# Dilated-attention weighing: two probsT buffers, weigh steps grouped in pairs, and a four-slot ring in PSUM bank 3 with matching evacuation

A Trainium2 kernel in raw Bass, reviewed for correctness before it was run.

## The reference

~~~python
import jax, jax.numpy as jnp
from jax import lax
import numpy as np
D_MODEL = 1024
BATCH = 1
SEQ = 512
DEPTH = 2
MEM_LEN = 256
HEAD_DIM = 64
DIL_HEADS = 6
DIL_PATTERNS = ((128, 1), (512, 4), (2048, 16))
DIL_BLOCK = 128
SGU_GROUPS = 4
SGU_GROUP_DIM = 64
SGU_CHUNK = 128
RET_HEADS = 6
RET_CHUNK = 128
ROPE_BASE = 10000.0
A_WIDTH = DIL_HEADS * HEAD_DIM
B_WIDTH = SGU_GROUPS * SGU_GROUP_DIM
C_WIDTH = RET_HEADS * HEAD_DIM
MIX_WIDTH = A_WIDTH + B_WIDTH + C_WIDTH
IN_SPLITS = (A_WIDTH, A_WIDTH, A_WIDTH, B_WIDTH, B_WIDTH, C_WIDTH, C_WIDTH, C_WIDTH, C_WIDTH)
IN_WIDTH = sum(IN_SPLITS)
X_HEADS = 4
X_HEAD_DIM = D_MODEL // X_HEADS
D_FF = 4 * D_MODEL
N_NORMS = 7
EPS = 1e-6
F32 = jnp.float32
kernel_name = "hybrid_dilated_sgu_retention_block"
def rms_norm(x, g):
    xf = x.astype(F32)
    y = xf * lax.rsqrt(jnp.mean(xf * xf, axis=-1, keepdims=True) + EPS)
    return (y * g.astype(F32)).astype(x.dtype)
def dilated_branch(q, k, v, window, dilation):
    B, S, H, E = q.shape
    L = S // dilation
    span = window // dilation
    assert span <= DIL_BLOCK
    nb = -(-L // DIL_BLOCK)
    Lp = nb * DIL_BLOCK
    def to_sub(t):
        t = t.reshape(B, L, dilation, H, E).transpose(0, 2, 1, 3, 4)
        t = jnp.pad(t, ((0, 0), (0, 0), (0, Lp - L), (0, 0), (0, 0)))
        return t.reshape(B, dilation, nb, DIL_BLOCK, H, E).astype(F32)
    def band(t):
        prev = jnp.pad(t, ((0, 0), (0, 0), (1, 0), (0, 0), (0, 0), (0, 0)))[:, :, :nb]
        return jnp.concatenate([prev, t], axis=3)
    qb = to_sub(q)
    kk = band(to_sub(k))
    vv = band(to_sub(v))
    s = jnp.einsum('brnqhe,brnkhe->brnhqk', qb, kk) * (E ** -0.5)
    qi = jnp.arange(DIL_BLOCK)[:, None] + DIL_BLOCK
    ki = jnp.arange(2 * DIL_BLOCK)[None, :]
    dist = qi - ki
    blk = jnp.arange(nb)[:, None, None]
    valid = (dist >= 0) & (dist <= span) & ((blk * DIL_BLOCK - DIL_BLOCK + ki) >= 0)
    s = jnp.where(valid[:, None], s, -jnp.inf)
    m = jnp.max(s, axis=-1, keepdims=True)
    p = jnp.exp(s - m)
    den = jnp.sum(p, axis=-1)
    den_t = den.transpose(0, 1, 2, 4, 3)
    o = jnp.einsum('brnhqk,brnkhe->brnqhe', p, vv) / den_t[..., None]
    lse = (m[..., 0] + jnp.log(den)).transpose(0, 1, 2, 4, 3)
    def from_sub(t):
        rest = t.shape[4:]
        t = t.reshape((B, dilation, Lp) + rest)[:, :, :L]
        return jnp.swapaxes(t, 1, 2).reshape((B, S) + rest)
    return from_sub(o), from_sub(lse)
def dilated_attention(q, k, v):
    outs, lses = [], []
    for window, dilation in DIL_PATTERNS:
        o, l = dilated_branch(q, k, v, window, dilation)
        outs.append(o)
        lses.append(l)
    w = jax.nn.softmax(jnp.stack(lses, 0), axis=0)
    out = jnp.sum(w[..., None] * jnp.stack(outs, 0), axis=0)
    B, S = out.shape[:2]
    return out.reshape(B, S, A_WIDTH)
def spatial_gating(u, v, w_s, b_s, ln_g, ln_b):
    B, S, _ = u.shape
    u = jax.nn.gelu(u.astype(F32))
    v = jax.nn.gelu(v.astype(F32))
    mu = jnp.mean(v, axis=-1, keepdims=True)
    var = jnp.mean(jnp.square(v - mu), axis=-1, keepdims=True)
    v = (v - mu) * lax.rsqrt(var + EPS) * ln_g.astype(F32) + ln_b.astype(F32)
    v = v.reshape(B, S // SGU_CHUNK, SGU_CHUNK, SGU_GROUPS, SGU_GROUP_DIM)
    w = w_s.astype(F32) * jnp.tril(jnp.ones((SGU_CHUNK, SGU_CHUNK), F32))
    s = jnp.einsum('gij,bnjgc->bnigc', w, v) + b_s.astype(F32).T[None, None, :, :, None]
    return u * s.reshape(B, S, B_WIDTH)
def retention(q, k, v, g, positions):
    B, S, H, E = q.shape
    half = E // 2
    inv = 1.0 / (ROPE_BASE ** jnp.linspace(0.0, 1.0, half, dtype=F32))
    ang = positions.astype(F32)[..., None] * inv
    cos = jnp.cos(ang)[:, :, None, :]
    sin = jnp.sin(ang)[:, :, None, :]
    def rot(t):
        t = t.astype(F32)
        t1, t2 = t[..., :half], t[..., half:]
        return jnp.concatenate([t1 * cos - t2 * sin, t2 * cos + t1 * sin], axis=-1)
    q = rot(q)
    k = rot(k) * (E ** -0.5)
    v = v.astype(F32)
    log_g = jnp.log1p(-jnp.power(2.0, -5.0 - jnp.arange(H, dtype=F32)))
    C = RET_CHUNK
    nc = S // C
    qc = q.reshape(B, nc, C, H, E)
    kc = k.reshape(B, nc, C, H, E)
    vc = v.reshape(B, nc, C, H, E)
    idx = jnp.arange(C, dtype=F32)
    rel = idx[:, None] - idx[None, :]
    decay = jnp.where(rel[None] >= 0,
                      jnp.exp(jnp.maximum(rel, 0.0)[None] * log_g[:, None, None]), 0.0)
    inner = jnp.einsum('bnihe,bnjhe->bnhij', qc, kc) * decay
    y_in = jnp.einsum('bnhij,bnjhe->bnihe', inner, vc)
    k_dec = jnp.exp((C - 1 - idx)[:, None] * log_g[None, :])
    kv = jnp.einsum('bnjhk,bnjhv->nbhkv', kc * k_dec[:, :, None], vc)
    chunk_decay = jnp.exp(C * log_g)[None, :, None, None]
    def step(state, kv_n):
        return chunk_decay * state + kv_n, state
    _, prev = lax.scan(step, jnp.zeros((B, H, E, E), F32), kv)
    prev = prev.transpose(1, 0, 2, 3, 4)
    q_dec = jnp.exp((idx + 1.0)[:, None] * log_g[None, :])
    y_x = jnp.einsum('bnihk,bnhkv->bnihv', qc * q_dec[:, :, None], prev)
    y = (y_in + y_x).reshape(B, S, H, E)
    mu = jnp.mean(y, axis=-1, keepdims=True)
    var = jnp.mean(jnp.square(y - mu), axis=-1, keepdims=True)
    y = (y - mu) * lax.rsqrt(var + EPS)
    return jax.nn.silu(g.astype(F32)) * y.reshape(B, S, H * E)
def memory_attention(h, m, wq, wkv, wo):
    B, S, _ = h.shape
    M = m.shape[1]
    q = (h @ wq).reshape(B, S, X_HEADS, X_HEAD_DIM).astype(F32)
    kv = (m @ wkv).reshape(B, M, 2, X_HEADS, X_HEAD_DIM).astype(F32)
    s = jnp.einsum('bshe,bmhe->bhsm', q, kv[:, :, 0]) * (X_HEAD_DIM ** -0.5)
    p = jax.nn.softmax(s, axis=-1)
    o = jnp.einsum('bhsm,bmhe->bshe', p, kv[:, :, 1]).reshape(B, S, D_MODEL)
    return o.astype(h.dtype) @ wo
def setup_inputs(seed: int = 0) -> dict:
    key = jax.random.key(seed)
    ks = jax.random.split(key, 16)
    nrm = jax.random.normal
    x = nrm(ks[0], (BATCH, SEQ, D_MODEL), F32)
    mem = nrm(ks[1], (BATCH, MEM_LEN, D_MODEL), F32)
    offset = jax.random.randint(ks[2], (BATCH, 1), 0, 4096, dtype=jnp.int32)
    positions = offset + jnp.arange(SEQ, dtype=jnp.int32)[None, :]
    norm_g = 1.0 + 0.02 * nrm(ks[3], (DEPTH, N_NORMS, D_MODEL), F32)
    w_in = nrm(ks[4], (DEPTH, D_MODEL, IN_WIDTH), F32) * D_MODEL ** -0.5
    sgu_w = nrm(ks[5], (DEPTH, SGU_GROUPS, SGU_CHUNK, SGU_CHUNK), F32) * SGU_CHUNK ** -0.5
    sgu_b = 1.0 + 0.01 * nrm(ks[6], (DEPTH, SGU_GROUPS, SGU_CHUNK), F32)
    sgu_ln_g = 1.0 + 0.02 * nrm(ks[7], (DEPTH, B_WIDTH), F32)
    sgu_ln_b = 0.01 * nrm(ks[8], (DEPTH, B_WIDTH), F32)
    w_out = nrm(ks[9], (DEPTH, MIX_WIDTH, D_MODEL), F32) * MIX_WIDTH ** -0.5
    x_wq = nrm(ks[10], (DEPTH, D_MODEL, D_MODEL), F32) * D_MODEL ** -0.5
    x_wkv = nrm(ks[11], (DEPTH, D_MODEL, 2 * D_MODEL), F32) * D_MODEL ** -0.5
    x_wo = nrm(ks[12], (DEPTH, D_MODEL, D_MODEL), F32) * D_MODEL ** -0.5
    w_up = nrm(ks[13], (DEPTH, D_MODEL, D_FF), F32) * D_MODEL ** -0.5
    w_down = nrm(ks[14], (DEPTH, D_FF, D_MODEL), F32) * D_FF ** -0.5
    return {"x": x, "mem": mem, "positions": positions, "norm_g": norm_g,
            "w_in": w_in, "sgu_w": sgu_w, "sgu_b": sgu_b, "sgu_ln_g": sgu_ln_g,
            "sgu_ln_b": sgu_ln_b, "w_out": w_out, "x_wq": x_wq, "x_wkv": x_wkv,
            "x_wo": x_wo, "w_up": w_up, "w_down": w_down}
def reference(x, mem, positions, norm_g, w_in, sgu_w, sgu_b, sgu_ln_g, sgu_ln_b,
              w_out, x_wq, x_wkv, x_wo, w_up, w_down):
    B, S, _ = x.shape
    cuts = [int(c) for c in np.cumsum(IN_SPLITS)[:-1]]
    for l in range(DEPTH):
        g = norm_g[l]
        h = rms_norm(x, g[0])
        z = h @ w_in[l]
        qa, ka, va, ub, vb, qc, kc, vc, gc = jnp.split(z, cuts, axis=-1)
        head = lambda t, n: t.reshape(B, S, n, HEAD_DIM)
        ya = dilated_attention(head(qa, DIL_HEADS), head(ka, DIL_HEADS), head(va, DIL_HEADS))
        yb = spatial_gating(ub, vb, sgu_w[l], sgu_b[l], sgu_ln_g[l], sgu_ln_b[l])
        yc = retention(head(qc, RET_HEADS), head(kc, RET_HEADS), head(vc, RET_HEADS), gc, positions)
        mix = jnp.concatenate([ya, yb, yc], axis=-1).astype(x.dtype)
        x = x + rms_norm(mix @ w_out[l], g[1])
        mem_n = rms_norm(mem, g[6])
        x = x + rms_norm(memory_attention(rms_norm(x, g[2]), mem_n, x_wq[l], x_wkv[l], x_wo[l]), g[3])
        h = rms_norm(x, g[4])
        f = jnp.square(jax.nn.relu(h @ w_up[l])) @ w_down[l]
        x = x + rms_norm(f, g[5])
    return x
_drawn_inputs = setup_inputs
def setup_inputs(seed=0):
    import zlib
    import numpy as np
    out = dict(_drawn_inputs(seed))
    spreads = {}
    factors = {}
    for name, (base, spread) in spreads.items():
        noise = np.random.default_rng([zlib.crc32(name.encode()), seed]).standard_normal(out[name].shape)
        drawn = base * np.exp(spread * noise) if base else spread * noise
        out[name] = __import__('jax').numpy.asarray(drawn.astype(out[name].dtype))
    for name, factor in factors.items():
        out[name] = (out[name] * factor).astype(out[name].dtype)
    return out
~~~

## The kernel before

This version passed the check below.

Parts that the change does not touch are left out, as marked.

~~~python
import itertools
from contextlib import ExitStack
import concourse.bass as bass
import concourse.mybir as mybir
import numpy as np
F32 = mybir.dt.float32
F32R = mybir.dt.float32r
BF16 = mybir.dt.bfloat16
I32 = mybir.dt.int32
ALU = mybir.AluOpType
ACT = mybir.ActivationFunctionType
AX_X = mybir.AxisListType.X
P = 128
DEPTH, S, D, MEM = 2, 512, 1024, 256
HD = 64
NH = 6
PAIRS = NH // 2
G = 4
XH, XD = 4, 256
FF = 4 * D
AW, BW, CW = NH * HD, G * HD, NH * HD
PATTERNS = ((128, 1), (512, 4), (2048, 16))
EPS = 1e-6
ROPE_BASE = 10000.0
HALF = HD // 2
T = S // P
MT = MEM // P
KC = D // P
BK = 4
MASKED = -1e30
A0, U0, C0 = 0, 3 * AW, 3 * AW + 2 * BW
JOBS = [
# ... lines 33 to 51 left out
KB = D // (BK * P)
FIRST_BLOCK = {j[0]: KB * i for i, j in enumerate(JOBS)}
HEAD_BLOCKS = KB * len(JOBS)
GROUPS = 4
UP_BLOCKS = 2 * KB
PRODUCTS = ("m1", "m5", "m6", "m2", "m7", "m3", "m4")
ADD_ORDER = ("m1", "m6", "m7", "m3", "m4")
GROUP_BLOCKS = UP_BLOCKS + len(PRODUCTS)
BLOCKS = HEAD_BLOCKS + GROUPS * GROUP_BLOCKS
RAW_GROUP = UP_BLOCKS + 1
RAWS = HEAD_BLOCKS + GROUPS * RAW_GROUP
ADDS = 2 * len(ADD_ORDER)
ASLOTS = 3
WSLOTS = 2
# ... lines 66 to 86 left out
BRANCH_JOBS = ("out0", "out1", "wo0", "wo1")
TILES_BEFORE = {}
# ... lines 89 to 92 left out
HEAD_TILES = _n
UP_TILES = 8
SPLIT_JOBS = ("qa", "ka")
X_SPLIT_JOBS = ("qx0", "qx1")
VM_SPLIT_JOBS = ("vm0", "vm1")
# ... lines 98 to 117 left out
BANK_USER = bank_users()
# ... lines 119 to 127 left out
STATS = {k: i for i, k in enumerate(stats_order())}
NORMED = {k: i for i, k in enumerate([("n1", t) for t in range(T)] + [("memv", t) for t in range(MT)]
                                     + [("n2", t) for t in range(T)] + [("n3", t) for t in range(T)]
                                     + [("memk", t) for t in range(MT)])}
HALVED = {(e, t): T * i + ((t + T // 2) % T if e == "e3" else t) for i, e in enumerate(("e1", "e2", "e3")) for t in range(T)}
BRANCHED = {(e, t): T * i + t for i, e in enumerate(("e1", "e2", "e3")) for t in range(T)}
GAINED = {(e, half, t): 2 * T * i + T * half + t for i, e in enumerate(("e1", "e2", "e3"))
          for half in range(2) for t in range(T)}
TURNED = {k: i for i, k in enumerate(
    [("n1", t) for t in range(T)] + [("mix", t) for t in range(T)] + [("memv", t) for t in range(MT)]
    + [("n2", t) for t in range(T)] + [("n3", t) for t in range(T)] + [("memk", t) for t in range(MT)])}
PROLOGUE = -1
FILLED = {"n1": "km0", "n2": "vm0"}
MEMORY_JOBS = ("km0", "km1", "vm0", "vm1")
def fill_slots(tiles):
    return [(1, tiles // 2 - 1), (1, tiles - 1), (2, tiles - 1), (3, tiles // 2 - 1)]
FILL_SQUARES = {"n1": {0: (0,), 1: (1,), 2: (2, 3)}, "n2": {0: (0, 1), 1: (2,), 2: (3,)}}
FILL_SLOTS = {"n1": [(2, 1), (2, 3), (3, 1), (3, 3)], "n2": fill_slots(MT)}
FILL_HI = {"n1": {2: (0, 1), 3: (2, 3)}, "n2": {1: (0,), 2: (1,), 3: (2, 3)}}
BLOCK_TILES = [j[5] for j in JOBS for _ in range(KB)] + GROUPS * ([4] * UP_BLOCKS + [2] * len(PRODUCTS))
LAYER_TILES = sum(BLOCK_TILES)
BY_BLOCK = [(kb, t) for kb in range(KB) for t in range(4)]
EARLY_PAIR = [(0, 0), (0, 1), (1, 0), (1, 1), (0, 2), (0, 3), (1, 2), (1, 3)]
def done(b, t=None):
    if b < 0:
        return -sum(BLOCK_TILES[b + 1:]) if b < -1 else 0
    first = FIRST_BLOCK["wo1"]
    if first <= b < first + KB:
        return sum(BLOCK_TILES[:first]) + EARLY_PAIR.index((b - first, T - 1 if t is None else t)) + 1
    return sum(BLOCK_TILES[:b]) + (BLOCK_TILES[b] if t is None else t + 1)
UNITS = T * NH
A_STEPS = UNITS + 3
STEP_BLOCK = FIRST_BLOCK["uv"]
XUNITS = XH // 2 * T
ROUND_LAG = 3
def round_of(r):
    both, i = divmod(r, 2)
    pair, t = divmod(2 * both, T)
    first = pair * BK + 2 * i
    return both, i, slice(first, first + 2), slice(t * P, (t + 2) * P)
def unit_step(b, t):
    j = (b - STEP_BLOCK) * T + t
    pause = (FIRST_BLOCK["qc"] - STEP_BLOCK) * T
    if j < 0 or pause <= j < pause + 2:
        return -1
    return j if j < pause else j - 2
DVE_LINKS = 33
POOL_LINKS = 41
GAIN = {"n1": 0, "e1": 1, "n2": 2, "e2": 3, "n3": 4, "e3": 5, "mem": 6}
GAIN_SLOT = {"n1": 0, "mem": 1, "n2": 0, "n3": 1, "e1": 2, "e2": 2, "e3": 2}
def shape_constants():
    i = np.arange(S)[:, None]
    j = np.arange(S)[None, :]
    count = np.zeros((S, S))
    for window, dilation in PATTERNS:
        count += (i >= j) & ((i - j) % dilation == 0) & (i - j <= window)
    logs = np.where(count > 0, np.log(np.maximum(count, 1)), MASKED).astype(np.float32)
    log_count = np.ascontiguousarray(logs[(T - 1) * P:])
    a = np.arange(P)
    upper = (a[:, None] <= a[None, :]).astype(np.float32)
    gamma = 1.0 - 2.0 ** (-5.0 - np.arange(NH))
    pos = np.arange(S, dtype=np.float64).reshape(T, P).T[:, :, None]
    decay = np.concatenate([gamma ** (pos + 1.0), gamma ** -(pos + 1.0) * HD ** -0.5], axis=2)
    inv = 1.0 / (np.float32(ROPE_BASE) ** np.linspace(0.0, 1.0, HALF, dtype=np.float32))
    return {
# ... lines 193 to 196 left out
        "c_inv": np.tile(inv.astype(np.float32)[None, :], (P, 1)),
    }
TURN = 2.0 * np.pi
# ... lines 200 to 206 left out
TURN_PIECES = turn_pieces()
ARENA_KIB = 68
# ... lines 209 to 212 left out
def trunk(nc, x, mem, positions, norm_g, w_in, sgu_w, sgu_b, sgu_ln_g, sgu_ln_b, w_out,
          x_wq, x_wkv, x_wo, w_up, w_down, c_ident, c_logcount, c_upper, c_decay, c_inv, out):
    weights = {"w_in": w_in, "w_out": w_out, "x_wq": x_wq, "x_wkv": x_wkv, "x_wo": x_wo}
    with ExitStack() as ctx:
        def sb(name, shape, dt=F32):
            return ctx.enter_context(nc.sbuf_tensor(name, shape, dt))
        KIB = 1024
# ... lines 220 to 224 left out
        ctx.enter_context(nc.sbuf_tensor("arena", [P, ARENA_KIB * KIB // 4], F32))
# ... lines 226 to 249 left out
        half_mean = sb("half_mean", [P, T])
        mem_start = -(-nc.sbuf_base // 32) * 32
        ctx.enter_context(nc.sbuf_tensor("mem_room", [P, MT * D + 8], F32))
        mems = nc.alloc_sbuf_tensor_at("mems", [P, MT, D], F32, offset=mem_start)
        sgu_raw = nc.alloc_sbuf_tensor_at("sgu_raw", [P, G, P], F32, offset=mem_start)
        sgu_T = nc.alloc_sbuf_tensor_at("sgu_T", [P, G, P], F32, offset=mem_start + 4 * G * P)
        sgu_bias = sb("sgu_bias", [P, G])
        ln_gain = sb("ln_gain", [P, BW])
# ... lines 258 to 266 left out
        x_rden = sb("x_rden", [P, XUNITS, 2])
        state = sb("state", [P, 2, PAIRS, P])
        x_neg = sb("x_neg", [P, 2, 2])
        x_top = sb("x_top", [P, 2, 2])
        table = sb("table", [P, 1])
        gn_sum = sb("gn_sum", [P, NH])
        gn_mean = sb("gn_mean", [P, NH])
        gn_var = sb("gn_var", [P, NH])
        gn_ve = sb("gn_ve", [P, NH])
        gn_rstd = sb("gn_rstd", [P, NH])
        def part(name, kib, shape, dt=F32):
            return nc.alloc_sbuf_tensor_at(name, shape, dt, offset=arena_start + int(kib * KIB))
        qa_hi = part("qa_hi", 0, [P, PAIRS, S], F32R)
        ka_hi = part("ka_hi", 6, [P, PAIRS, S], F32R)
        qa_lo = part("qa_lo", 48, [P, PAIRS, S], F32R)
        ka_lo = part("ka_lo", 54, [P, PAIRS, S], F32R)
        va = part("va", 12, [P, T, AW])
        vs = part("vs", 18, [P, T, BW])
        qkc = part("qkc", 22, [P, T, 2 * CW])
        vc = part("vc", 34, [P, T, CW])
        probs = part("probs", 40, [P, 2, S])
        probsT = part("probsT", 44, [P, 2, S])
        rot = nc.alloc_sbuf_tensor_at("rot", [P, 3, 2 * NH * HALF], F32, offset=hs_start)
        qkT = part("qkT", 0, [P, 2, CW])
        innerT = part("innerT", 3, [P, NH, P])
        yc = part("yc", 6, [P, T, CW])
        yc2 = part("yc2", 12, [P, CW])
        kmT = part("kmT", 60, [P, KC, MEM])
        vm_hi = part("vm_hi", 8, [P, MT, D], F32R)
        vm_lo = part("vm_lo", 0, [P, MT, D], F32R)
        x_probs = part("x_probs", 16, [P, 2, 512])
        xpT_hi = [part(f"xpT_hi{i}", at, [P, 2 * MT, 2 * P], F32R) for i, at in enumerate((20, 40))]
        xpT_lo = nc.alloc_sbuf_tensor_at("xpT_lo", [P, 2, 2 * MT, 2 * P], F32R, offset=mem_start)
        memT_hi = part("memT_hi", 44, [P, KC, MEM], F32R)
        memT_lo = part("memT_lo", 52, [P, KC, MEM], F32R)
        kmT_lo = part("kmT_lo", 60, [P, KC, MEM], F32R)
        kmT_hi = nc.alloc_sbuf_tensor_at("kmT_hi", [P, KC, MEM], F32R, offset=hs_start)
        qx_hi = part("qx_hi", 24, [P, KC, S], F32R)
        qx_lo = part("qx_lo", 44, [P, KC, S], F32R)
        half_squares = {"e1": part("half_squares", 16, [P, T, 512], BF16),
                        "e3": squares[:].rearrange("p a (b c) -> p (a b) c", c=512)}
        half_squares["e2"] = half_squares["e1"]
        u = part("u", 0, [P, KC, S])
# ... lines 310 to 313 left out
        turns = part("turns", 42, [P, T, HALF])
        w_hs = nc.alloc_sbuf_tensor_at("w_hs", [P, BK, 512], F32, offset=hs_start)
        w_more = part("w_more", 44, [P, 3, BK, 512])
        top, bottom = slice(S // 2, S), slice(0, S // 2)
        a11, a21 = u[:, 0:BK, top], u[:, 0:BK, bottom]
        a12, a22 = u[:, BK:KC, top], u[:, BK:KC, bottom]
        ROWS = {"m1": a11, "m2": a12, "m6": a11, "m5": a5[:], "m7": a21, "m3": a22, "m4": a12}
# ... lines 321 to 324 left out
        proj = ctx.enter_context(nc.psum_tensor("proj", [P, 4, 512], F32))
        work = ctx.enter_context(nc.psum_tensor("work", [P, 4, 512], F32))
        per_layer, start_of = {}, {}
        def counted(name, per, start=0):
            sem = ctx.enter_context(nc.semaphore(name))
# ... lines 330 to 333 left out
        waits_passed = ctx.enter_context(nc.semaphore("waits_passed"))
        first_loaded = ctx.enter_context(nc.semaphore("first_loaded"))
        ident_loaded = ctx.enter_context(nc.semaphore("ident_loaded"))
        mem_first = [ctx.enter_context(nc.semaphore(f"mem_first{t}")) for t in range(MT)]
        w_first = [ctx.enter_context(nc.semaphore(f"w_first{h}")) for h in range(2)]
        w_first_hi = ctx.enter_context(nc.semaphore("w_first_hi"))
        w_first_lo = ctx.enter_context(nc.semaphore("w_first_lo"))
        const_loaded = ctx.enter_context(nc.semaphore("const_loaded"))
        x_loaded = [ctx.enter_context(nc.semaphore(f"x_loaded{t}")) for t in range(T)]
        setup_done = ctx.enter_context(nc.semaphore("setup_done"))
        dve_setup = ctx.enter_context(nc.semaphore("dve_setup"))
        trig_done = ctx.enter_context(nc.semaphore("trig_done"))
        stored = ctx.enter_context(nc.semaphore("stored"))
# ... lines 347 to 361 left out
        mem_summed = ctx.enter_context(nc.semaphore("mem_summed"))
        mem_rooted = ctx.enter_context(nc.semaphore("mem_rooted"))
# ... lines 364 to 552 left out
        def _(pe):
# ... lines 554 to 560 left out
            pe.wait_ge(ident_loaded, 16)
            def three_passes(dst, l_hi, l_lo, r_hi, r_lo, first, last, more=False):
                nc.tensor.matmul(dst, l_hi, r_hi, start=first, stop=False, skip_group_check=more)
                nc.tensor.matmul(dst, l_hi, r_lo, start=False, stop=False, skip_group_check=more)
                return nc.tensor.matmul(dst, l_lo, r_hi, start=False, stop=last, skip_group_check=more)
            def block_tile(b_slot, kb, mode, t, moving, hi, lo, cols, at=0, bank=None):
                for k in range(BK):
                    c = kb * BK + k
                    first, last = c == 0, kb == KB - 1 and k == BK - 1
                    if mode == "tok":
                        r = slice(t * P, (t + 1) * P)
                        mm = three_passes(proj[:, t if bank is None else bank, 0:moving], hi[:, c, r], lo[:, c, r],
                                          w_hi[:, b_slot, k, 0:cols], w_lo[:, b_slot, k, 0:cols], first, last)
                    else:
                        r = slice(t * P, (t + 1) * P)
                        tokens = slice(at, at + moving)
                        mm = three_passes(proj[:, t, tokens], w_hi[:, b_slot, k, r], w_lo[:, b_slot, k, r],
                                          hi[:, c, tokens], lo[:, c, tokens], first, last)
                return mm
            def turn(l, key, src, first=0):
                n = TURNED[key]
                if l is not PROLOGUE:
                    pe.wait_ge(turned_lo, nth(turned_lo, l, 2 * n - 2))
                for half in range(2):
                    for k in range(0 if half else first, BK):
                        c = half * BK + k
                        mm = nc.tensor.transpose(work[:, 2 * (n % 2) + half, k * P:(k + 1) * P],
                                                 src[:, c * P:(c + 1) * P], ident[:])
                    mm.then_inc(turned, 1)
            def turned_in(l, key):
                pe.wait_ge(turned_lo, nth(turned_lo, l, 2 * TURNED[key] + 2))
            def a_scores(l, u):
                t, h = divmod(u, NH)
                p, n = h // 2, max(t + 1, 2) * P
                if u == 0:
                    pe.wait_ge(emptied, nth(emptied, l, TILES_BEFORE["uv"]))
                    pe.wait_ge(qk_lo, nth(qk_lo, l, 2 * PAIRS))
                    pe.wait_ge(turned_lo, nth(turned_lo, l, 2 * TURNED["n1", T - 1] + 2))
                    pe.wait_ge(sgu_ready, nth(sgu_ready, l, 1))
                pe.wait_ge(masked, nth(masked, l, u))
                q = slice(t * P, (t + 1) * P)
                passes = ((qa_hi, ka_hi), (qa_hi, ka_lo), (qa_lo, ka_hi))
                for i, (left, right) in enumerate(passes):
                    for head in range(2):
                        rows = slice(HD * head, HD * (head + 1))
                        mm = nc.tensor.matmul(work[:, head, 0:n], left[rows, p, q], right[rows, p, 0:n],
                                              start=i == 0, stop=i == len(passes) - 1)
                        if i == len(passes) - 1:
                            mm.then_inc(scored, 1)
            def a_turn(l, u):
                pe.wait_ge(p_normed, nth(p_normed, l, u + 1))
                pe.wait_ge(p_copied, nth(p_copied, l, u))
                for j in range(u // NH + 1):
                    mm = nc.tensor.transpose(work[:, 2, j * P:(j + 1) * P], probs[:, u % 2, j * P:(j + 1) * P], ident[:])
                mm.then_inc(p_turned, 1)
            def a_weigh(l, u):
                t, h = divmod(u, NH)
                p = h // 2
                pe.wait_ge(p_copied, nth(p_copied, l, u + 2))
                pe.wait_ge(a_out, nth(a_out, l, t))
                for j in range(t + 1):
                    for head in range(2):
                        mm = nc.tensor.matmul(work[HD * head:HD * (head + 1), 3, p * P:(p + 1) * P],
                                              va[:, j, (h + head) * HD:(h + head + 1) * HD],
                                              probsT[:, head, j * P:(j + 1) * P], start=j == 0, stop=j == t)
                        if j == t:
                            mm.then_inc(weighed, 1)
            def a_step(l, j):
                if j == UNITS + 1:
                    a_turn(l, UNITS - 1)
                if j % 2:
                    return
                if 2 <= j < UNITS + 2:
                    a_turn(l, j - 2)
                if j >= 4:
                    a_weigh(l, j - 4)
                if j < UNITS:
                    a_scores(l, j)
                if 2 <= j < UNITS:
                    a_turn(l, j - 1)
            def sgu_weights(l):
                pe.wait_ge(sgu_loaded, nth(sgu_loaded, l, 64))
                pe.wait_ge(turned_lo, nth(turned_lo, l, 2 * TURNED["n1", T - 1] + 2))
                for g in range(G):
                    mm = nc.tensor.transpose(work[:, 0, g * P:(g + 1) * P], sgu_raw[:, g], ident[:])
                mm.then_inc(sgu_turned, 1)
            def sgu_mix(l):
                pe.wait_ge(ln_done, nth(ln_done, l, 1))
                pe.wait_ge(masked, nth(masked, l, UNITS))
                for g in range(G):
                    mm = nc.tensor.matmul(work[:, g // 2, (g % 2) * 256:(g % 2 + 1) * 256].rearrange("p (t c) -> p t c", t=T),
                                          sgu_T[:, g], vs[:, :, g * HD:(g + 1) * HD], start=True, stop=True)
                    if g % 2:
                        mm.then_inc(gated, 1)
            def c_turn(l, c):
                if c == 0:
                    pe.wait_ge(gate_out, nth(gate_out, l, 1))
                    pe.wait_ge(a_out, nth(a_out, l, T))
                pe.wait_ge(rotated, nth(rotated, l, c + 1))
                pe.wait_ge(c_copied, nth(c_copied, l, c))
                pe.wait_ge(c_state, nth(c_state, l, c))
                for i in range(2):
                    for p in range(PAIRS):
                        mm = nc.tensor.transpose(work[:, i, p * P:(p + 1) * P],
                                                 qkc[:, c, i * CW + p * P:i * CW + (p + 1) * P], ident[:])
                mm.then_inc(c_turned, 1)
            def c_products(l, c):
# ... lines 668 to 670 left out
                for h in range(NH):
                    lo, p = HD * (h % 2), h // 2
                    mm = nc.tensor.matmul(work[:, 2 + h % 2, p * P:(p + 1) * P],
                                          qkT[lo:lo + HD, 1, p * P:(p + 1) * P],
                                          qkT[lo:lo + HD, 0, p * P:(p + 1) * P], start=True, stop=True)
                mm.then_inc(c_inner, 1)
                pe.wait_ge(emptied, nth(emptied, l, TILES_BEFORE["vc"] + c + 1))
                if c == T - 1:
                    return
                for p in range(PAIRS):
                    mm = nc.tensor.matmul(work[:, 0, p * P:(p + 1) * P], qkc[:, c, CW + p * P:CW + (p + 1) * P],
                                          vc[:, c, p * P:(p + 1) * P], start=True, stop=True)
                mm.then_inc(c_kv, 1)
# ... lines 684 to 907 left out
        def _(act):
# ... lines 909 to 969 left out
            def mix_hi(l, t):
                n = TURNED["mix", t]
                act.wait_ge(turned, nth(turned, l, 2 * n + 1))
                act.wait_ge(a_out, nth(a_out, l, t + 1))
                nc.scalar.activation(hT_hi[:, 0:PAIRS, t * P:(t + 1) * P],
                                     ys[:, t, 0:AW].rearrange("p (k c) -> p k c", k=PAIRS),
                                     ACT.Copy).then_inc(turned_hi, 1)
                act.wait_ge(turned, nth(turned, l, 2 * n + 2))
                nc.scalar.activation(hT_hi[:, PAIRS:KC, t * P:(t + 1) * P], turned_mix(n), ACT.Copy).then_inc(turned_hi, 1)
            def empty(l, b, t):
                name, _, _, cols, _, _, moving = JOBS[b // KB]
# ... lines 981 to 988 left out
                elif name == "qa":
                    dst, scale = qa_hi[:, t], HD ** -0.5
                elif name == "ka":
                    dst = ka_hi[:, t]
                elif name == "uv":
                    nc.scalar.activation(ys[:, t, AW:AW + BW], proj[:, t, 0:BW], func)
                    src, dst = proj[:, t, BW:2 * BW], vs[:, t]
                elif name in ("qc", "kc"):
                    lo = CW * (name == "kc")
                    dst = qkc[:, t, lo:lo + CW]
                elif name == "vc":
                    dst = vc[:, t]
                elif name == "gc":
                    dst, func = ys[:, t, AW + BW:D], ACT.Silu
                elif name in ("km0", "km1"):
                    dst = kmT[:, 4 * int(name[-1]) + t]
                elif name in ("vm0", "vm1"):
                    lo = 512 * int(name[-1])
                    dst = vm_hi[:, t, lo:lo + 512]
                else:
                    dst, scale = qx_hi[:, 4 * int(name[-1]) + t], XD ** -0.5
                nc.scalar.activation(dst, src, func, scale=scale).then_inc(emptied, 1)
            def a_step(l, j):
                if j % 2:
                    return
                for i in range(2):
                    u = j - 2 + i
                    if 0 <= u < UNITS:
                        n = (u // NH + 1) * P
                        act.wait_ge(p_turned, nth(p_turned, l, u + 1))
                        act.wait_ge(weighed, nth(weighed, l, u - 1))
                        nc.scalar.copy(probsT[:, u % 2, 0:n], work[:, 2, 0:n]).then_inc(p_copied, 1)
                    u = j + i
                    if u < UNITS:
                        n = (u // NH + 1) * P
                        act.wait_ge(masked, nth(masked, l, u + 1))
                        nc.scalar.activation(probs[:, u % 2, 0:n], probs[:, u % 2, 0:n], ACT.Exp, scale=-1.0,
                                             bias=neg_max[:, u % 2, 0:1], accum_out=den[:, u:u + 1]).then_inc(exped, 1)
            def c_copy(l, c):
                act.wait_ge(c_turned, nth(c_turned, l, c + 1))
                nc.scalar.copy(qkT[:], work[:, 0:2, 0:CW]).then_inc(c_copied, 1)
            def x_step(l, j):
                if j >= ROUND_LAG:
                    _, _, chunks, tokens = round_of(j - ROUND_LAG)
                    act.wait_ge(x_weighed, nth(x_weighed, l, j - ROUND_LAG + 1))
                    nc.scalar.activation(hT_hi[:, chunks, tokens], work[:, 3].rearrange("p (k c) -> p k c", k=2),
                                         ACT.Copy).then_inc(x_hi, 1)
                if 1 <= j <= XUNITS:
                    u = j - 1
                    both = u // 2
                    act.wait_ge(x_turned, nth(x_turned, l, u + 1))
                    act.wait_ge(x_weighed, nth(x_weighed, l, 2 * both - 2))
                    nc.scalar.activation(xpT_hi[both % 2][:, :, u % 2 * P:(u % 2 + 1) * P],
# ... lines 1042 to 1049 left out
            def after_tile(l, b, t):
# ... lines 1051 to 1058 left out
                j = unit_step(b, t)
                if 0 <= j < A_STEPS:
                    a_step(l, j)
                k = (b - FIRST_BLOCK["gc"]) * T + t + 2
# ... lines 1063 to 1199 left out
        def _(dve):
# ... lines 1201 to 1251 left out
            def add_both(l, g, name):
                for i in range(2):
                    add_product(l, g, name, i)
            def gather(l, name, place):
                bank = 0 if name == "m5" else 2
                g, before = {"c22": (GROUPS - 2, "m7"), "c21": (GROUPS - 2, "m3"), "c11": (GROUPS - 1, "m1")}[place]
# ... lines 1258 to 1292 left out
            def gain(l, e, half, t):
# ... lines 1294 to 1300 left out
                dve.wait_ge(gain_loaded[e], at1)
                nc.vector.tensor_tensor(ys[:, t, h], ys[:, t, h] if e == "e3" else proj[:, t],
                                        gains[:, GAIN_SLOT[e], h], ALU.mult).then_inc(gained, 1)
            def update(l, e, t):
                at0, at1 = values(dve, nth(rooted, l, STATS[e, t] + 1), nth(gained, l, GAINED[e, 1, t] + 1))
                dve.wait_ge(rooted, at0)
                dve.wait_ge(gained, at1)
                nc.vector.scalar_tensor_tensor(out=xs[:, t], in0=ys[:, t], scalar=rstd[:, STATS[e, t]], in1=xs[:, t],
                                               op0=ALU.mult, op1=ALU.add).then_inc(x_ready, 1)
            def update_last(l):
# ... lines 1311 to 1313 left out
                for half in range(2):
                    at = (slice(None), T - 1, slice(half * 512, (half + 1) * 512))
                    nc.vector.scalar_tensor_tensor(out=xs[at], in0=ys[at], scalar=rstd[:, r], in1=xs[at],
                                                   op0=ALU.mult, op1=ALU.add).then_inc(x_ready, 1)
            def turn_lo(l, key, hi, lo, t):
# ... lines 1319 to 1325 left out
                n = (u // NH + 1) * P
                dve.wait_ge(exped, nth(exped, l, u + 1))
                nc.vector.reciprocal(rden[:, u:u + 1], den[:, u:u + 1]).then_inc(den_turned, 1)
                dve.wait_ge(den_turned, nth(den_turned, l, u + 1))
                nc.vector.tensor_scalar(probs[:, u % 2, 0:n], probs[:, u % 2, 0:n], rden[:, u:u + 1], None,
                                        ALU.mult).then_inc(p_normed, 1)
            def a_mask(l, u):
                t = u // NH
                n = (t + 1) * P
                dve.wait_ge(scored, nth(scored, l, u + 1))
                dve.wait_ge(p_turned, nth(p_turned, l, u - 1))
                nc.vector.tensor_tensor_reduce(out=probs[:, u % 2, 0:n], in0=work[:, u % 2, 0:n],
                                               in1=log_count[:, S - n:S],
                                               scale=-1.0, scalar=3e38, op0=ALU.add, op1=ALU.min,
                                               accum_out=neg_max[:, u % 2, 0:1]).then_inc(masked, 1)
            def a_step(l, j):
                if j % 2:
                    for u in (j - 1, j):
                        if u < UNITS:
                            a_scale(l, u)
                    return
                if j >= 4 and (j - 4) % NH == NH - 2:
                    t = (j - 4) // NH
                    dve.wait_ge(weighed, nth(weighed, l, (t + 1) * NH))
                    nc.vector.tensor_copy(ys[:, t, 0:AW], work[:, 3, 0:AW]).then_inc(a_out, 1)
                for u in (j, j + 1):
                    if u < UNITS:
                        a_mask(l, u)
            def mix_lo(l, t):
                n = TURNED["mix", t]
                dve.wait_ge(turned_hi, nth(turned_hi, l, 2 * n + 1))
                at = (slice(None), slice(0, PAIRS), slice(t * P, (t + 1) * P))
                nc.vector.tensor_tensor(hT_lo[at], ys[:, t, 0:AW].rearrange("p (k c) -> p k c", k=PAIRS),
                                        hT_hi[at].bitcast(F32), ALU.subtract).then_inc(turned_lo, 1)
                dve.wait_ge(turned_hi, nth(turned_hi, l, 2 * n + 2))
                at = (slice(None), slice(PAIRS, KC), slice(t * P, (t + 1) * P))
                nc.vector.tensor_tensor(hT_lo[at], turned_mix(n), hT_hi[at].bitcast(F32), ALU.subtract).then_inc(turned_lo, 1)
            def layer_norm(l, links):
                dve.wait_ge(gelu_done, nth(gelu_done, l, 1))
                for t in range(T):
                    last = nc.vector.bn_stats(ln_stats[:, t], vs[:, t])
                last.then_inc(dve_link, 1)
                dve.wait_ge(dve_link, nth(dve_link, l, next(links)))
                for t in range(T):
                    last = nc.vector.bn_aggr(ln_mv[:, t], ln_stats[:, t])
                last.then_inc(ln_var, 1)
# ... lines 1372 to 1377 left out
            def gate(l):
                for g in range(G):
                    dve.wait_ge(gated, nth(gated, l, g // 2 + 1))
                    dst = ys[:, :, AW + g * HD:AW + (g + 1) * HD]
                    last = nc.vector.scalar_tensor_tensor(
                        out=dst, in0=work[:, g // 2, (g % 2) * 256:(g % 2 + 1) * 256].rearrange("p (t c) -> p t c", t=T),
# ... lines 1384 to 1408 left out
            def group_centre(l, links, c):
# ... lines 1410 to 1412 left out
                nc.vector.reduce_sum(gn_sum[:], y, AX_X).then_inc(dve_link, 1)
                dve.wait_ge(dve_link, nth(dve_link, l, next(links)))
                nc.vector.tensor_scalar(gn_mean[:], gn_sum[:], 1.0 / HD, None, ALU.mult).then_inc(dve_link, 1)
                dve.wait_ge(dve_link, nth(dve_link, l, next(links)))
                nc.vector.tensor_tensor(ych, y, spread(gn_mean[:], HD), ALU.subtract).then_inc(c_centred, 1)
            def group_spread(l, links, c):
                dve.wait_ge(c_centred, nth(c_centred, l, c + 1))
                nc.vector.tensor_tensor(yc2[:], yc[:, c], yc[:, c], ALU.mult).then_inc(dve_link, 1)
                dve.wait_ge(dve_link, nth(dve_link, l, next(links)))
                nc.vector.reduce_sum(gn_var[:], yc2[:].rearrange("p (h e) -> p h e", h=NH), AX_X).then_inc(gn_var_done, 1)
            def group_scale(l, links, c):
                ych = yc[:, c].rearrange("p (h e) -> p h e", h=NH)
                dve.wait_ge(gn_root, nth(gn_root, l, c + 1))
                nc.vector.tensor_tensor(ych, ych, spread(gn_rstd[:], HD), ALU.mult).then_inc(dve_link, 1)
                dve.wait_ge(dve_link, nth(dve_link, l, next(links)))
            def c_gate(l, c):
                dve.wait_ge(emptied, nth(emptied, l, TILES_BEFORE["gc"] + c + 1))
                nc.vector.tensor_tensor(ys[:, c, AW + BW:D], ys[:, c, AW + BW:D], yc[:, c], ALU.mult).then_inc(c_out, 1)
            def x_normalise(l, links, j):
                if 2 <= j <= XUNITS + 1:
# ... lines 1433 to 1437 left out
                if 1 <= j <= XUNITS:
                    u = j - 1
                    dve.wait_ge(x_exped, nth(x_exped, l, u + 1))
                    nc.vector.reciprocal(x_rden[:, u], x_den[:, u]).then_inc(dve_link, 1)
                    dve.wait_ge(dve_link, nth(dve_link, l, next(links)))
                    two = x_probs[:, u % 2].rearrange("p (h m) -> p h m", h=2)
                    nc.vector.tensor_tensor(two, two, spread(x_rden[:, u], MEM), ALU.mult).then_inc(x_normed, 1)
            def x_peak(l, links, j):
                if j < XUNITS:
                    dve.wait_ge(x_scored, nth(x_scored, l, j + 1))
                    nc.vector.reduce_max(x_top[:, j % 2], work[:, j % 2].rearrange("p (h m) -> p h m", h=2), AX_X).then_inc(dve_link, 1)
                    dve.wait_ge(dve_link, nth(dve_link, l, next(links)))
                    dve.wait_ge(x_exped, nth(x_exped, l, j - 1))
                    nc.vector.tensor_scalar(x_neg[:, j % 2], x_top[:, j % 2], -1.0, None, ALU.mult).then_inc(x_max, 1)
# ... lines 1452 to 1706 left out
        def _(pool):
# ... lines 1708 to 1711 left out
            def root(l, links, key):
                r = STATS[key]
                pool.wait_ge(summed, nth(summed, l, r + 1))
                nc.gpsimd.tensor_scalar(meansq[:, r % 2], sumsq[:, r % 2], 1.0 / D, EPS, ALU.mult, ALU.add).then_inc(pool_link, 1)
                pool.wait_ge(pool_link, nth(pool_link, l, next(links)))
                nc.gpsimd.tensor_tensor(rstd[:, r], meansq[:, r % 2], minus_half[:, 0:1], ALU.pow).then_inc(rooted, 1)
            def branch_halves(l, links, e):
                pool.wait_ge(half_summed, nth(half_summed, l, BRANCHED[e, T - 1] + 1))
                nc.gpsimd.tensor_scalar(half_mean[:], half_sum[:], EPS, None, ALU.add).then_inc(pool_link, 1)
                pool.wait_ge(pool_link, nth(pool_link, l, next(links)))
            def branch_root(l, links, e, t):
                r = STATS[e, t]
                pool.wait_ge(summed, nth(summed, l, r + 1))
                nc.gpsimd.tensor_tensor(meansq[:, r % 2], sumsq[:, r % 2], half_mean[:, t:t + 1], ALU.add).then_inc(pool_link, 1)
                pool.wait_ge(pool_link, nth(pool_link, l, next(links)))
                nc.gpsimd.tensor_tensor(rstd[:, r], meansq[:, r % 2], minus_half[:, 0:1], ALU.pow).then_inc(rooted, 1)
            def mlp_group(l, g):
# ... lines 1729 to 1764 left out
            def rotate(l, links, t):
# ... lines 1766 to 1774 left out
                nc.gpsimd.tensor_tensor(x2, x2, cs, ALU.mult).then_inc(pool_link, 1)
                pool.wait_ge(pool_link, nth(pool_link, l, next(links)))
                nc.gpsimd.tensor_tensor(x1, a, b_, ALU.subtract)
                nc.gpsimd.tensor_tensor(x2, x2, c, ALU.add).then_inc(pool_link, 1)
                pool.wait_ge(pool_link, nth(pool_link, l, next(links)))
                every = qkc[:, t].rearrange("p (h e) -> p h e", e=HD)
                nc.gpsimd.tensor_tensor(every, every, spread(decay[:, t], HD),
# ... lines 1782 to 1789 left out
            for l in range(DEPTH):
# ... lines 1791 to 1794 left out
                nc.gpsimd.tensor_scalar(ln_ve[:], ln_mv[:, :, 1], EPS, None, ALU.add).then_inc(pool_link, 1)
                pool.wait_ge(pool_link, nth(pool_link, l, next(links)))
                nc.gpsimd.tensor_tensor(ln_rstd[:], ln_ve[:], minus_half[:, 0:T], ALU.pow).then_inc(ln_root, 1)
                pool.wait_ge(ln_scaled, nth(ln_scaled, l, 1))
# ... lines 1799 to 1801 left out
                nc.gpsimd.tensor_tensor(vs[:], vs[:], g4, ALU.mult).then_inc(pool_link, 1)
                pool.wait_ge(pool_link, nth(pool_link, l, next(links)))
                nc.gpsimd.tensor_tensor(vs[:], vs[:], s4, ALU.add).then_inc(ln_done, 1)
                pool.wait_ge(trig_done, 2)
# ... lines 1806 to 1808 left out
                for c in range(T):
                    pool.wait_ge(gn_var_done, nth(gn_var_done, l, c + 1))
                    nc.gpsimd.tensor_scalar(gn_ve[:], gn_var[:], 1.0 / HD, EPS, ALU.mult, ALU.add).then_inc(pool_link, 1)
                    pool.wait_ge(pool_link, nth(pool_link, l, next(links)))
                    nc.gpsimd.tensor_tensor(gn_rstd[:], gn_ve[:], minus_half[:, 0:NH], ALU.pow).then_inc(gn_root, 1)
                branch_halves(l, links, "e1")
# ... lines 1815 to 1830 left out
NAMES = ["x", "mem", "positions", "norm_g", "w_in", "sgu_w", "sgu_b", "sgu_ln_g", "sgu_ln_b", "w_out",
         "x_wq", "x_wkv", "x_wo", "w_up", "w_down"]
def kernel(**inputs):
# ... lines 1834 to 1842 left out
    for name, a in given.items():
        arrays[f"in_{name}_dram"] = a
        args.append(nc.dram_tensor(f"in_{name}_dram", a.shape, _mybir.dt.from_np(a.dtype), kind="ExternalInput").ap())
    args.append(nc.dram_tensor("out_dram", (1, S, D), _mybir.dt.float32, kind="ExternalOutput").ap())
# ... lines 1847 to 1850 left out
~~~

## The change

The change lets TensorE issue the probability-times-value products of two head pairs together at every second even step, rather than one pair per step. To allow this, `probsT` gets a second buffer in the unused upper half of the memory room. The products go round a ring of `WEIGH_SLOTS = 4` column slots in `work[:, 3]`, so the next token tile's first pair need not wait for the previous tile's evacuation. VectorE then copies each tile's three pairs out of the ring, in two pieces where they wrap.

~~~diff
--- before.py
+++ after.py
@@ -164,8 +164,14 @@
     both, i = divmod(r, 2)
     pair, t = divmod(2 * both, T)
     first = pair * BK + 2 * i
     return both, i, slice(first, first + 2), slice(t * P, (t + 2) * P)
+WEIGH_SLOTS = 4
+def weighed_at(j):
+    return (j - 6, j - 4) if j >= 6 and j % 4 == 2 else ()
+def weighed_by(t):
+    last = NH * (t + 1) - 2
+    return next(j for j in range(A_STEPS) if last in weighed_at(j))
 def unit_step(b, t):
     j = (b - STEP_BLOCK) * T + t
     pause = (FIRST_BLOCK["qc"] - STEP_BLOCK) * T
     if j < 0 or pause <= j < pause + 2:
@@ -284,9 +290,10 @@
         vs = part("vs", 18, [P, T, BW])
         qkc = part("qkc", 22, [P, T, 2 * CW])
         vc = part("vc", 34, [P, T, CW])
         probs = part("probs", 40, [P, 2, S])
-        probsT = part("probsT", 44, [P, 2, S])
+        probsT = [part("probsT_a", 44, [P, 2, S]),
+                  nc.alloc_sbuf_tensor_at("probsT_b", [P, 2, S], F32, offset=mem_start + 8 * G * P)]
         rot = nc.alloc_sbuf_tensor_at("rot", [P, 3, 2 * NH * HALF], F32, offset=hs_start)
         qkT = part("qkT", 0, [P, 2, CW])
         innerT = part("innerT", 3, [P, NH, P])
         yc = part("yc", 6, [P, T, CW])
@@ -614,16 +621,19 @@
                     mm = nc.tensor.transpose(work[:, 2, j * P:(j + 1) * P], probs[:, u % 2, j * P:(j + 1) * P], ident[:])
                 mm.then_inc(p_turned, 1)
             def a_weigh(l, u):
                 t, h = divmod(u, NH)
-                p = h // 2
+                place = u // 2 % WEIGH_SLOTS
                 pe.wait_ge(p_copied, nth(p_copied, l, u + 2))
-                pe.wait_ge(a_out, nth(a_out, l, t))
+                if u >= 2 * WEIGH_SLOTS:
+                    pe.wait_ge(a_out, nth(a_out, l, (u - 2 * WEIGH_SLOTS) // NH + 1))
+                else:
+                    pe.wait_ge(a_out, nth(a_out, l, 0))
                 for j in range(t + 1):
                     for head in range(2):
-                        mm = nc.tensor.matmul(work[HD * head:HD * (head + 1), 3, p * P:(p + 1) * P],
+                        mm = nc.tensor.matmul(work[HD * head:HD * (head + 1), 3, place * P:(place + 1) * P],
                                               va[:, j, (h + head) * HD:(h + head + 1) * HD],
-                                              probsT[:, head, j * P:(j + 1) * P], start=j == 0, stop=j == t)
+                                              probsT[u // 2 % 2][:, head, j * P:(j + 1) * P], start=j == 0, stop=j == t)
                         if j == t:
                             mm.then_inc(weighed, 1)
             def a_step(l, j):
                 if j == UNITS + 1:
@@ -631,10 +641,10 @@
                 if j % 2:
                     return
                 if 2 <= j < UNITS + 2:
                     a_turn(l, j - 2)
-                if j >= 4:
-                    a_weigh(l, j - 4)
+                for u in weighed_at(j):
+                    a_weigh(l, u)
                 if j < UNITS:
                     a_scores(l, j)
                 if 2 <= j < UNITS:
                     a_turn(l, j - 1)
@@ -1015,10 +1025,10 @@
                     u = j - 2 + i
                     if 0 <= u < UNITS:
                         n = (u // NH + 1) * P
                         act.wait_ge(p_turned, nth(p_turned, l, u + 1))
-                        act.wait_ge(weighed, nth(weighed, l, u - 1))
-                        nc.scalar.copy(probsT[:, u % 2, 0:n], work[:, 2, 0:n]).then_inc(p_copied, 1)
+                        act.wait_ge(weighed, nth(weighed, l, u - u % 2 - 2))
+                        nc.scalar.copy(probsT[u // 2 % 2][:, u % 2, 0:n], work[:, 2, 0:n]).then_inc(p_copied, 1)
                     u = j + i
                     if u < UNITS:
                         n = (u // NH + 1) * P
                         act.wait_ge(masked, nth(masked, l, u + 1))
@@ -1343,12 +1353,18 @@
                     for u in (j - 1, j):
                         if u < UNITS:
                             a_scale(l, u)
                     return
-                if j >= 4 and (j - 4) % NH == NH - 2:
-                    t = (j - 4) // NH
+                for t in range(T):
+                    if j != weighed_by(t):
+                        continue
                     dve.wait_ge(weighed, nth(weighed, l, (t + 1) * NH))
-                    nc.vector.tensor_copy(ys[:, t, 0:AW], work[:, 3, 0:AW]).then_inc(a_out, 1)
+                    first = PAIRS * t % WEIGH_SLOTS
+                    whole = min(PAIRS, WEIGH_SLOTS - first)
+                    copies = [(first, 0, whole)] + ([(0, whole, PAIRS - whole)] if whole < PAIRS else [])
+                    for place, p, n in copies:
+                        last = nc.vector.tensor_copy(ys[:, t, p * P:(p + n) * P], work[:, 3, place * P:(place + n) * P])
+                    last.then_inc(a_out, 1)
                 for u in (j, j + 1):
                     if u < UNITS:
                         a_mask(l, u)
             def mix_lo(l, t):
~~~

## The check

The check is the build for the chip, then a run in the instruction-level simulator with its race detector on. The run must end, and the outputs must be finite and agree with the reference within bounds. The ways it can end:

A. it passes
B. a data race: two accesses to the same memory (SBUF, PSUM or DRAM) that nothing orders, a PSUM bank conflict among them
C. a semaphore race: a wait that different increments can meet, or an increment or clear that is not ordered with a wait and can change what the wait sees
D. deadlock or hang: instructions wait on each other for ever, whether the build finds the cycle, the simulator stops, or the run times out
E. NaN or inf turns up in an output or on the way
F. wrong values: finite, but they differ from the reference by more than the check allows
G. a read of memory that was never written or still holds another tile's data, or an access out of bounds
H. the build refuses the kernel: no space, an operand or instruction that the hardware rules do not allow, or a check of the builder such as low-precision accumulation
I. the chip stops the program with an error

## The review, before the run

**Schedule.** `UNITS` is 24 and `A_STEPS` is 27. `weighed_at` gives j=6:(0,2), 10:(4,6), 14:(8,10), 18:(12,14), 22:(16,18), 26:(20,22). All twelve pairs appear once and in order, so `weighed` still gains 24 a layer. `weighed_by` gives steps 10, 14, 22 and 26.

**probsT buffers.** ACT writes pair k into buffer k%2 after `act.wait_ge(weighed, nth(weighed, l, u - u % 2 - 2))`. `a_weigh(v)` brings the count to v+2, so this is exactly the completion of pair k-2. Twelve pairs is even, so the buffer parity carries into layer 1: there u=0 waits for the previous layer's 22, which is pair 10. Safe.

**Deadlock.** At j≡2 mod 4, ACT needs `a_weigh(j-6)`. TensorE issues it in the same step, after `a_turn(j-2)` and before `a_turn(j-1)`, and its inputs were copied at ACT step j-4. At j≡0 the needed weigh was issued at step j-2. VectorE's wait at step 10 needs `a_weigh(4)`, which precedes `a_scores(10)`. No cycle found.

**Slot reuse in bank 3.** Pair k uses slot k%4. The wait `(u - 8)//6 + 1` gives a_out 1,1,1,2,2,2,3,3 for u=8..22, which is the tile of the slot's previous pair each time. No slot is overwritten before it is copied.

**Evacuation layout.** `first` is 0, 3, 2, 1. The copies are (0,0,3); (3,0,1)+(0,1,2); (2,0,2)+(0,2,1); (1,0,3). Columns and widths match `ys`, and the increment on the last of two in-order copies covers both.

**Bank sharing in bank 3.** The old code made every new tile's products wait for `a_out` of the tile before. TensorE therefore never wrote `work[:, 3]` while VectorE read it. The ring protects slots but not the bank.

At step 10 TensorE issues `a_weigh(4)` and then `a_weigh(6)`. The second has u < 8, so it waits only for `a_out` 0 and for `p_copied` 8. `a_turn(8)` already waited for that same `p_copied` value, so nothing holds it. It writes slot 3 with four fp32 matmuls over all 128 partitions.

VectorE is released by `dve.wait_ge(weighed, ... (t + 1) * NH)` at 6, which `a_weigh(4)` reaches. It then reads `work[:, 3, 0:384]`. No semaphore orders that read against `a_weigh(6)` in either direction.

The same happens at step 22. The wait for 18 is met by `a_weigh(16)`, while `a_weigh(18)` needs only a_out 2 and runs eight matmuls into slot 1. VectorE meanwhile reads slots 2, 3 and 0. Steps 14 and 26 end on the tile's last pair, so they do not have this problem.

The columns are disjoint, but the Trainium skill's PSUM page says that two engines on one bank and quadrant collide even at different columns, reads included. The visible code elsewhere gives each producer its own bank, for example `work[:, g // 2, ...]` with one `gated` per bank.

**Written bits.** Each accumulation group closes before the next start in its quadrants, and the two heads lie in different quadrants. Finished data survives the clearing of the bits.

**Second buffer's room.** `probsT_b` covers bytes 4096 to 8191 of the 8224-byte room. It lies above `sgu_T` but over `mems[:, 1]` and `xpT_lo`. Earlier memory reads are ordered through the km jobs and the score chain. The later memory reload is not shown and not changed. If it waits only on work before `a_weigh(22)`, it could overlap `a_weigh(22)` at step 26. This is a second doubt, later in the run.

**Numerics.** Same products in the same order, same dtypes. Nothing changes.

Least trust: the evacuation of `work[:, 3]` at steps 10 and 22 beside the second weigh of the same step.

A 0.17, B 0.73, C 0.02, D 0.03, E 0.01, F 0.02, G 0.01, H 0.01, I 0.00

Forecast: B

## The result

The version failed with a data race.

~~~text
PsumBankConflict: PSUM bank conflict (core 0): DVE READ(work) and the earlier PE WRITE(work) both use PSUM bank 7, partitions 0-31, and nothing orders them: the earlier instruction is PE instruction #700 and engine DVE is only synchronized with PE instructions through #697. Two engines may not access one 2048-byte PSUM bank within the same 32-partition quadrant at the same time, reads included and whether or not their bytes overlap (here partitions 0-63 on PE and 0-127 on DVE): the bank is one single-ported RAM per partition and the hardware does not arbitrate. On trn2 the NEFF runs to completion and NRT reports TRAINIUM_NC_ERROR_TYPE_PSUM_COLLISION (NRT_EXEC_COMPLETED_WITH_ERR, code 1004), a colliding read can return corrupted data and a colliding Activation or DVE write is mostly dropped; measured for every pairing of a PE write, an Activation read or write and a DVE read or write in one block, clean across quadrants and across banks. Order the two with a semaphore wait, or put them on different banks. (neuron-cc's scheduler fences such pairs, in a pass concourse does not run; Tile serializes the accesses to each PSUM bank.)
Prior Instruction I-1258 :  PE Matmult out=[dt.float32@work_set+1920:[[2048, 64], [1, 128]]] in=[dt.float32@probsT_b_62_set+128:[[1024, 128], [1, 128]], dt.float32@va_56_set+384:[[1536, 128], [1, 64]]] start_tensor_calc=False stop_tensor_calc=True tile_size=(128, 64) tile_position=(0, 0)  update:S[weighed]++1
Current Instruction I-11043 : DVE TensorCopy wait:S[weighed]>=8 out=[dt.float32@ys_set:[[4096, 128], [1, 384]]] in=[dt.float32@work_set+1536:[[2048, 128], [1, 384]]]  update:S[a_out]++1
~~~

## The repair

A later version passed the same check. Against the failing version:

~~~diff
--- before.py
+++ after.py
@@ -618,36 +618,34 @@
                 pe.wait_ge(p_normed, nth(p_normed, l, u + 1))
                 pe.wait_ge(p_copied, nth(p_copied, l, u))
                 for j in range(u // NH + 1):
                     mm = nc.tensor.transpose(work[:, 2, j * P:(j + 1) * P], probs[:, u % 2, j * P:(j + 1) * P], ident[:])
                 mm.then_inc(p_turned, 1)
             def a_weigh(l, u):
                 t, h = divmod(u, NH)
                 place = u // 2 % WEIGH_SLOTS
                 pe.wait_ge(p_copied, nth(p_copied, l, u + 2))
-                if u >= 2 * WEIGH_SLOTS:
-                    pe.wait_ge(a_out, nth(a_out, l, (u - 2 * WEIGH_SLOTS) // NH + 1))
-                else:
-                    pe.wait_ge(a_out, nth(a_out, l, 0))
                 for j in range(t + 1):
                     for head in range(2):
                         mm = nc.tensor.matmul(work[HD * head:HD * (head + 1), 3, place * P:(place + 1) * P],
                                               va[:, j, (h + head) * HD:(h + head + 1) * HD],
                                               probsT[u // 2 % 2][:, head, j * P:(j + 1) * P], start=j == 0, stop=j == t)
                         if j == t:
                             mm.then_inc(weighed, 1)
             def a_step(l, j):
                 if j == UNITS + 1:
                     a_turn(l, UNITS - 1)
                 if j % 2:
                     return
                 if 2 <= j < UNITS + 2:
                     a_turn(l, j - 2)
+                if weighed_at(j):
+                    pe.wait_ge(a_out, nth(a_out, l, sum(weighed_by(t) < j for t in range(T))))
                 for u in weighed_at(j):
                     a_weigh(l, u)
                 if j < UNITS:
                     a_scores(l, j)
                 if 2 <= j < UNITS:
                     a_turn(l, j - 1)
             def sgu_weights(l):
                 pe.wait_ge(sgu_loaded, nth(sgu_loaded, l, 64))
                 pe.wait_ge(turned_lo, nth(turned_lo, l, 2 * TURNED["n1", T - 1] + 2))
@@ -1351,19 +1349,19 @@
             def a_step(l, j):
                 if j % 2:
                     for u in (j - 1, j):
                         if u < UNITS:
                             a_scale(l, u)
                     return
                 for t in range(T):
                     if j != weighed_by(t):
                         continue
-                    dve.wait_ge(weighed, nth(weighed, l, (t + 1) * NH))
+                    dve.wait_ge(weighed, nth(weighed, l, weighed_at(j)[-1] + 2))
                     first = PAIRS * t % WEIGH_SLOTS
                     whole = min(PAIRS, WEIGH_SLOTS - first)
                     copies = [(first, 0, whole)] + ([(0, whole, PAIRS - whole)] if whole < PAIRS else [])
                     for place, p, n in copies:
                         last = nc.vector.tensor_copy(ys[:, t, p * P:(p + n) * P], work[:, 3, place * P:(place + n) * P])
                     last.then_inc(a_out, 1)
                 for u in (j, j + 1):
                     if u < UNITS:
                         a_mask(l, u)
~~~

## Which parts matter

Each of these was run through the same check:

- only the part of the repair at lines 627 to 630 (from `if u >= 2 * WEIGH_SLOTS:`) of the failing version: failed with a data race, as before
- only the part of the repair at lines 645 to 645 (from `for u in weighed_at(j):`) of the failing version: failed with a data race, as before
- only the part of the repair at lines 1360 to 1360 (from `dve.wait_ge(weighed, nth(weighed, l, (t + 1) * NH))`) of the failing version: passed the check

## Why

**Fault.** Two things together cause it, once `a_weigh` no longer waits for `a_out` of the tile before. TensorE now issues two weighs in a row, `for u in weighed_at(j):`. VectorE still waits only for the last pair of the tile it copies, `dve.wait_ge(weighed, nth(weighed, l, (t + 1) * NH))`. When the second weigh belongs to the next tile, it writes `work[:, 3]` while VectorE may be reading that bank.

**Order of events.** For t=0, `weighed_by(0)` is 10 and `weighed_at(10)` is (4, 6). `a_weigh(4)` closes tile 0 and brings `weighed` to 6 for the layer, which is all that VectorE asks for. `a_weigh(6)` comes next on TensorE. Its `a_out` wait is for 0, because 6 < 8, and its `p_copied` target of 8 was already waited for by `a_turn(8)` earlier in the step. So it may run at once, into slot 3, while VectorE reads columns 0 to 383.

**Matching the message.**
- The write at `work_set+1920` is 1536 + 3*128, which is slot 3.
- Its probability operand starts at 128 in `probsT_b`, so j=1. Its `va` operand at 384 is token block 1, head 0. That is `a_weigh(6)`, j=1, head 0.
- The read at `work_set+1536` with 384 columns into `ys_set` is the tile 0 copy.
- The instruction numbers fit. If #697 is the last of the two matmuls of `a_weigh(4)`, then #698 and #699 are j=0 of `a_weigh(6)`, and #700 is j=1, head 0.
- Four `proj` banks come first, so `work[:, 3]` is bank 7.
- The printed wait is 8, not 6. That fits a starting value of 2 for `weighed`. The call that sets it is left out above, so this is inferred.

The columns are disjoint, and that does not help, because the rule is per bank and quadrant.

**What repairs it.** The runs of parts decide. The VectorE wait alone passed. It becomes `weighed_at(j)[-1] + 2`, giving 8, 12, 20 and 24 in place of 6, 12, 18 and 24. Only tiles 0 and 2 change, and those are the two whose step ends on the next tile's pair. VectorE now reads after both weighs have completed. This is a real ordering by semaphore and not a silenced check. It adds no cycle: `a_weigh(6)` and `a_weigh(18)` need nothing from the copy that now waits for them.

**What does not.** The two TensorE parts each failed as before. Removing the `a_out` waits from `a_weigh` only loosens TensorE. The new batch wait asks for 0 copies at step 10, so it cannot hold `a_weigh(6)`.

The opposite direction, a later weigh against an earlier copy, was already covered. `a_weigh(8)` waits for `a_out` 1. `a_weigh(12)` also asks `a_out` for 1, although tile 1's copy is the second one. However, `a_turn(14)`, earlier on TensorE, waits for `p_normed` 15. `a_scale(14)` raises that at VectorE step 15, after the copy at step 14. The wait of `a_weigh(12)` for `p_copied` 14 orders it too: ScalarE makes that copy after its exp of unit 14, which waits for `masked` 15, and `a_mask(14)` follows tile 1's copy on VectorE. The batch wait makes this ordering explicit (2 at step 18), and the check did not need it.

**Not settled.** The message reports tile 0. That tile 2 at step 22 would conflict too follows from the arithmetic: `a_weigh(18)` waits for `a_out` 2 and for a `p_copied` of 20 that `a_turn(20)` already waited for, and VectorE waits for 18. A repair that changed the wait for tile 0 alone was not run.

## On a chip

Yes, it can do harm if the two accesses overlap in time: the Trainium skill's page "PSUM — Partial Sum Buffer" reports that a TensorE write and a VectorE read in one bank and quadrant collide even at disjoint columns. The hardware does not stall, readers mostly get wrong data, and the run ends with status 1004, although near the edge of the overlap wrong data can come without the error. How often this kernel's two instructions would overlap on a chip was not run.

## The review in hindsight

The forecast was right, and the deciding step was to ask about the bank after the slots had been cleared: "The ring protects slots but not the bank." It then counted step 10 out. `a_weigh(6)` waits for `a_out` 0 and an already met `p_copied` 8, while VectorE is released at 6. The tool's message names exactly that pair of accesses.

One direction was not traced. "Steps 14 and 26 end on the tile's last pair, so they do not have this problem" closes only the weighs of the same step. `a_weigh(12)`, in the next batch after step 14, waits for `a_out` 1 and not 2, so that wait alone would let it write the bank during tile 1's copy. Other waits close it, among them `a_turn(14)` waiting for `p_normed` 15, which VectorE raises after that copy. The review did not trace this.

The second doubt, about the room under `probsT_b`, was marked as conditional on code not shown. The passing versions keep that buffer where it is, so the check found no fault there.

## What to carry to other kernels

When a change packs more producer results into one PSUM bank as a ring of slots, check the ordering per bank and 32-partition quadrant as well as per slot; disjoint columns do not make a TensorE write and a VectorE read safe together. When producer steps are grouped, check whether the consumer's wait covers the last instruction of the group that touches the bank, and not just the last one whose data it needs; check also that no instruction it then waits for waits in turn for that consumer, which would deadlock. Check both directions: the writes issued just before the read, and the next batch after it.
